# A change to a kernel

A Trainium2 kernel in raw Bass. Each change is traced through the code before it is run; then its result is given, and at the end why.

## The inputs

From the reference program:

~~~python
D_MODEL = 1024
BATCH = 1
SEQ = 512
DEPTH = 1
D_CONV = D_MODEL
CONV_A_WIDTH = 3
EXPAND = 2
D_INNER = EXPAND * D_MODEL
HEAD_DIM = 64
N_HEADS = D_INNER // HEAD_DIM
N_GROUPS = 4
D_STATE = 128
SSD_CONV_WIDTH = 4
CHUNK = 128
D_XBC = D_INNER + 2 * N_GROUPS * D_STATE
D_FF = 2816
FFN_CONV_WIDTH = 3
N_IN = 2 * D_MODEL + 3 * D_CONV + D_INNER + D_XBC + N_HEADS
EPS = 1e-5
DT_MIN = 1e-3
DT_MAX = 1e-1
HGRN_KDIM = 128
HGRN_VDIM = 128
HGRN_HEADS = D_MODEL // HGRN_KDIM
HGRN_WIDTH = HGRN_HEADS * HGRN_KDIM
GLA_CHUNK = 64
SG_CHUNK = 128
SG_GROUP_CH = 128
SG_GROUPS = D_MODEL // SG_GROUP_CH
SG_WIDTH = SG_GROUPS * SG_GROUP_CH
IN_SPLITS = (HGRN_WIDTH, HGRN_WIDTH, HGRN_WIDTH, HGRN_WIDTH, HGRN_WIDTH,
             SG_WIDTH, SG_WIDTH, SG_WIDTH, D_MODEL, D_MODEL)
IN_WIDTH = 5 * HGRN_WIDTH + 3 * SG_WIDTH + 2 * D_MODEL
RMS_EPS = 1e-6
LN_EPS = 1e-5
LB_FLOOR = 1e-20
_drawn_inputs = setup_inputs
def setup_inputs(seed=0):
    out = dict(first_inputs(seed))
    for name, value in second_inputs(seed + 1).items():
        if name != "x":
            out[name + "_2"] = value
    return out
def setup_inputs(seed=0):
    import zlib
    import numpy as np
    out = dict(_drawn_inputs(seed))
    spreads = {}
    factors = {'ssd_conv_b': 3.712,
     'd_skip': 7.921,
     'ssd_norm_w': 5.303,
     'norm_ffn_w': 3.828,
     'ffn_conv_b': 5.904,
     'gnorm_w_2': 4.373,
     'ln_w_2': 6.084,
     'ln_b_2': 30.778,
     'b_s_2': 2.825}
    for name, (base, spread) in spreads.items():
        noise = np.random.default_rng([zlib.crc32(name.encode()), seed]).standard_normal(out[name].shape)
        drawn = base * np.exp(spread * noise) if base else spread * noise
        out[name] = __import__('jax').numpy.asarray(drawn.astype(out[name].dtype))
    for name, factor in factors.items():
        out[name] = (out[name] * factor).astype(out[name].dtype)
    return out
~~~

## The kernel

This version passes the check below. Parts that the changes do not touch are left out, as marked.

~~~python
from contextlib import ExitStack
import numpy as np
import concourse.bass as bass
from concourse import mybir
P = 128
T = 512
D = 1024
KT = D // P
D_INNER = 2 * D
HEADS = 32
HEAD_DIM = 64
GROUPS = 4
# ... lines 13 to 16 left out
NCH = T // P
# ... lines 18 to 24 left out
ACCS = 3
LEVELS = (64, 32, 16, 8, 4)
# ... lines 27 to 62 left out
def first_stream():
    keys = []
    for j in range(KT):
        keys += [("conv_c", j), ("conv_v", j), ("conv_b", j)]
    keys += [("dt", 0)]
    keys += [("gate_a", j) for j in range(KT)]
    keys += [("a_out", j) for j in range(KT)]
    keys += SSD_ZONE + S_OUT
    keys += [("o", j) for j in range(KT)]
    for j in range(FT):
        keys += [("up1", j), ("up3", j)]
    keys += [("down", j, part) for j in range(KT) for part in range(3)]
    return keys
BATCHES = [("vt", 0), ("vt", 1), ("it", 0)]
BATCH = {b: n for n, b in enumerate(BATCHES)}
PER_BATCH = 4
def batch_blocks(*batches):
    return [b + (m,) for b in batches for m in range(PER_BATCH)]
PROLOGUE = batch_blocks(*BATCHES[:2]) + [("f", 0), ("b", 0), ("q", 0)] + batch_blocks(BATCHES[2])
TURNED = 4
FILL = [
    [("u", 0), ("gb", 0), ("u", 1), ("gb", 1), ("u", 2)],
    [("u", 3), ("gb", 2), ("u", 4), ("gb", 3), ("gb", 4)],
    [("u", 5), ("gb", 5), ("u", 6), ("gb", 6), ("u", 7), ("gb", 7)],
    [("mb", 0), ("mb", 1), ("mb", 2), ("mb", 3)],
    [("mb", 4), ("mb", 5), ("mb", 6), ("mb", 7)],
    [("pb", 0), ("pb", 1), ("pb", 2), ("pb", 3)],
    [("pb", 4), ("pb", 5), ("pb", 6), ("pb", 7)],
    [("ma", j) for j in range(KT)],
]
MIXES = [[], [0, 1], [2, 3], [4, 5], [6, 7], [], [], []]
VISIT = [
    ([("gb", 0), ("gb", 1)], [("u", 0), ("u", 1)], []),
    ([("gb", 2), ("gb", 3)], [("u", 2), ("u", 3), ("u", 4)], []),
    ([("gb", 4), ("gb", 5), ("gb", 6)], [("u", 5), ("u", 6)], []),
    ([("gb", 7)], [("u", 7)], [("mb", 0), ("mb", 1), ("mb", 2)]),
    ([], [], [("mb", 3), ("mb", 4), ("mb", 5), ("mb", 6)]),
    ([], [], [("mb", 7)]),
    ([], [], []),
    ([], [], []),
]
def head_blocks(h):
    s = FILL[h]
    if h == KT - 1:
        return [("ga", h)] + s
    s = s[:1] + ([("i", h + 1)] if h + 1 >= TURNED else []) + s[1:]
    return [("f", h + 1), ("b", h + 1), s[0], s[1], ("q", h + 1), s[2], ("ga", h)] + s[3:]
STEPS = 20
def half_steps(h):
    n = 2 * len(head_blocks(h))
    if n == STEPS:
        return [[q] for q in range(STEPS)]
    assert n == STEPS - 2
    return [[q] for q in range(16)] + [[16, 17], [18, 19]]
# ... lines 117 to 127 stand in the diff
    out = [("roots",)]
    for h in range(KT):
        out += [("values", h)] if h >= TURNED else []
        out += [("keys", h, 0), ("keys", h, 1)]
        out += [("mix", j) for j in MIXES[h][1:]]
    return {k: n for n, k in enumerate(out)}
def fourth_uses():
    out = []
    for h in range(KT):
        if h:
            out += [("stat", h - 1)]
        out += [("mix", j) for j in MIXES[h][:1]] + [("state", h, 0), ("state", h, 1)]
    out += [("stat", KT - 1)]
    return {k: n for n, k in enumerate(out)}
TURN, FOURTH = turns(), fourth_uses()
EARLY, MIXED, FFN_ROWS, SECOND_EARLY, SECOND = range(5)
ROOTED = (MIXED, SECOND)
LATE = 2
def stream():
    keys = first_stream() + PROLOGUE
    for h in range(KT):
        keys += head_blocks(h)
    keys += [("pa", j) for j in range(KT)] + [("out", j) for j in range(KT)]
    return keys
STREAM = stream()
AT = {k: n for n, k in enumerate(STREAM)}
NBLK = len(STREAM)
assert len(AT) == NBLK
def tiles():
    order, out, n = {}, {}, 0
    for k in STREAM:
        if k[:2] not in order:
            order[k[:2]] = n
            n += 3 if k[:2] in BATCH else 1
        out[k] = order[k[:2]]
    return out
TILE = tiles()
def build(nc, x_in, wall, par_in, consts_in, masks_in, ws_in, bs_in, spill, running, decays, out):
    ctx = ExitStack()
    with ctx:
# ... lines 168 to 191 left out
        masks = fixed("masks", [P, len(LEVELS), T], U8)
# ... lines 193 to 231 left out
        Btok = place("Btok", [P, NCH, P], F32, t0 + 48 * K)
        sig_s = [place(f"sig_s{j}", [P, T], F32, at) for j, at in enumerate(
            [t0 + (48 + 2 * j) * K for j in range(4)] + [t0 + 32 * K, t0 + 34 * K, acum_at, acum_at + 2 * K])]
        early_high = place("early_high", [P, KT, T], F32R, t0 + 16 * K)
        early_low = place("early_low", [P, KT, T], F32R, t0 + 32 * K)
        y_low = place("y_low", [P, 2 * KT, T], F32R, act_at)
        f_high = place("f_high", [P, FT, T], F32R, F)
        f_low = place("f_low", [P, FT, T], F32R, F + 44 * K)
        h1_raw = place("h1_raw", [P, T], F32, F + 88 * K)
        h1_conv = place("h1_conv", [P, T], F32, F + 90 * K)
        h3_raw = place("h3_raw", [P, T], F32, F + 92 * K)
        sq = place("sq", [P, 2, T], F32, F + 94 * K)
        sq_b = place("sq_b", [P, 2, T], F32, F + 98 * K)
        rs = place("rs", [P, T], F32, F + 102 * K)
        sums_b = place("sums_b", [P, T], F32, F + 104 * K)
        scaled = place("scaled", [P, 2, T], F32, F + 106 * K)
        rs_square = place("rs_square", [P, T], F32, F + 113 * K)
        sq_first = place("sq_first", [P, KT, T], F32, F)
        rs_b = place("rs_b", [P, T], F32, tok_at)
        n_tmp = place("n_tmp", [P, T], F32, tok_at)
        zone = [F]
        def here(name, shape, dtype=F32):
            at = zone[0]
            zone[0] += -(-int(np.prod(shape[1:])) * 4 // 32) * 32
            return place(name, shape, dtype, at)
        VG = here("VG", [P, KT, T])
        bh_at = zone[0]
        GB = here("GB", [P, KT, T])
        b_high = place("b_high", [P, KT, T], F32R, bh_at)
        SA = place("SA", [P, KT, T], F32, bh_at)
        bl_at = zone[0]
        UG = here("UG", [P, KT, T])
        b_low = place("b_low", [P, KT, T], F32R, bl_at)
        n_high_rows = place("n_high_rows", [P, KT, T], F32R, bh_at)
        n_low_rows = place("n_low_rows", [P, KT, T], F32R, bl_at)
        ya_high = place("ya_high", [P, KT, T], F32R, bl_at)
        Ya = place("Ya", [P, KT, T], F32, x_at)
        ya_low = place("ya_low", [P, KT, T], F32R, x_at)
        ga_at = zone[0]
        AG = here("AG", [P, 2, 2, 2, T])
# ... lines 272 to 278 stand in the diff
        edge_q = here("edge_q", [P, 2, NCH - 1, P])
        Sd = here("Sd", [P, 2, NCH - 1, P])
        k_tok = here("k_tok", [P, NCH - 1, P])
        rsum = here("rsum", [P, T // BOTTOM])
        resets = here("resets", [P, T])
        sq_high = here("sq_high", [P, T], F32R)
        sq_low = here("sq_low", [P, T], F32R)
        mixed = here("mixed", [P, T])
        bs_row = here("bs_row", [P, KT, P])
        tots = here("tots", [P, 2, 2, NCH])
        dtot = here("dtot", [P, 2, NCH])
        ext = [sums[:], here("ext_back", [P, T + 8])]
        by_token = place("by_token", [P, 6, NCH], F32, F + 115 * K)
        r_tok, v_mean, v_squares, v_scale = by_token[:, 0], by_token[:, 3], by_token[:, 4], by_token[:, 5]
        end = (nc.sbuf_usable_end - NPAR * 4) // 64 * 64
        assert zone[0] <= end and F + 116 * K <= end, (zone[0], F, end)
        ps = [ctx.enter_context(nc.psum_tensor(f"bank{k}", [P, T], F32)) for k in range(8)]
        side = ps[ACCS:]
        landed = [sem(f"landed{s}") for s in range(RAW_RING)]
        hi_done, lo_done, block_done = sem("hi_done"), sem("lo_done"), sem("block_done")
        acc_free = [sem(f"acc_free{s}") for s in range(ACCS)]
        s_par, s_cst, s_masks, s_out = sem("s_par"), sem("s_cst"), sem("s_masks"), sem("s_out")
        s_x = [sem(f"s_x{k}") for k in range(KT)]
        s_norm = sem("s_norm")
        half_landed, hi_half, lo_half = [sem(f"half_landed{s}") for s in range(2)], sem("hi_half"), sem("lo_half")
        vstep, astep = sem("vstep"), sem("astep")
        s_init, s_fin = sem("s_init"), sem("s_fin")
        n_sq, n_sum, n_stat, n_root, n_prod = (sem(f"norm_{k}") for k in "sq sum stat root prod".split())
        s_moved, r_done, batch_done, batch_taken = sem("s_moved"), sem("r_done"), sem("batch_done"), sem("batch_taken")
        n_scaled, n_high, s_split = sem("norm_scaled"), sem("norm_high"), sem("s_split")
        a_used, a_split = sem("a_used"), sem("a_split")
        d_ln, d_acum, d_exp, d_done, d_turned, d_tok = (
            sem(f"dt_{k}") for k in "ln acum exp done turned tok".split())
        c_tap, c_silu = sem("conv_tap"), sem("conv_silu")
        s3_done, s3_free, st_done, st_taken, s_scaled = (
            sem(f"ssd_{k}") for k in "third third_free state state_taken scaled".split())
        s_min, s_exp, s_mat, s_y, s_ytaken = (sem(f"ssd_{k}") for k in "min exp mat y ytaken".split())
        s_decay, d_high = sem("s_decay"), sem("dt_high")
        s_rows, s_row = sem("ssd_rows"), [sem(f"ssd_row{k}") for k in range(4)]
        z_done, y_gated, g_sq, g_sum, g_root = (sem(k) for k in "z_done y_gated g_sq g_sum g_root".split())
# ... lines 319 to 329 left out
        x_diff, x_exp, x_pair, x_mm, x_put = (sem(f"hg_{k}") for k in "diff exp pair mm put".split())
# ... lines 331 to 352 left out
        def batch_bank(b, c):
            return ps[(TILE[b + (0,)] + c) % ACCS] if c < 3 else side[4 - BATCH[b] % 2]
# ... lines 355 to 364 left out
        def mix_bank(j):
            return side[2] if ("mix", j) in TURN else side[4]
# ... lines 367 to 370 left out
        def third_bank(use):
            return side[3 * (THIRD[use] % 2)]
# ... lines 373 to 375 left out
        def wait_for(eng, s, count):
            if count > 0:
                eng.wait_ge(s, count)
# ... lines 379 to 414 left out
        def _(pe):
# ... lines 416 to 472 left out
            def stat(n, both=False):
                pe.wait_ge(n_sum, KT * (n + 1))
                for part, total in enumerate((sums, sums_b)[:2 if both else 1]):
                    pe.matmul(side[part][:], ones, total[:], start=True, stop=True).then_inc(n_stat, 1)
            HALF = T // 2
            def last_block():
# ... lines 479 to 481 left out
                for half, acc in enumerate((bank(key), side[2])):
# ... lines 483 to 491 left out
            def last_stat(half):
                ts_ = slice(half * HALF, half * HALF + HALF)
                for count, s, total in ((3 * KT + KT - 1, n_sum, sums), (4 * KT + half, n_sq, sq[:, (KT - 1) % 2])):
                    pe.wait_ge(s, count)
                    ins = pe.matmul(side[half][:, 0:HALF], ones, total[:, ts_], start=s is n_sum, stop=s is n_sq)
                ins.then_inc(n_stat, 1)
            def turn(use, src, chunks):
                wait_for(pe, t_free, TURN[use])
                for n, c in enumerate(chunks):
                    ins = pe.transpose(side[2][:, n * P:(n + 1) * P], src[:, c * P:(c + 1) * P], ident)
# ... lines 502 to 524 left out
            def roots_by_token():
                pe.wait_ge(r_done, 1)
                for c in range(NCH):
                    ins = pe.matmul(side[2][:, c:c + 1], rs_b[:, c * P:(c + 1) * P], ident[:, 0:1], start=True, stop=True)
                ins.then_inc(t_done, 1)
            def token_sums():
                pe.wait_ge(s_ws, 16)
                for half in range(2):
                    ins = pe.matmul(side[half][:], ones, ws_t[:, half * KT // 2:(half + 1) * KT // 2].rearrange("p k t -> p (k t)"),
# ... lines 534 to 538 left out
            for _ in range(3):
                pe.matmul(side[1][:], conv_p[:, 0:P], conv_p[:], start=True, stop=True)
# ... lines 541 to 559 left out
            for j in range(3):
                for c in range(NCH):
                    k = j * NCH + c
                    ins = pe.transpose(side[0][:, k * HEADS:(k + 1) * HEADS], dtw[:, j, c * P:(c + 1) * P],
# ... lines 564 to 584 left out
            def new_states(g):
                pe.wait_ge(s_scaled, 4 * g + 4)
                pe.wait_ge(s3_free, THIRD[("b", g)] + 1)
                for c in range(NCH - 1):
                    if c == 0:
                        pe.matmul(third(("state", g))[:], Btok[:, c], xdec[:, c], start=True, stop=True).then_inc(s3_done, 1)
                    else:
                        wait_for(pe, s_ytaken, 4 * (g - 1) + 2 + c)
                        pe.matmul(side[2 * c][:], Btok[:, c], xdec[:, c], start=True, stop=True).then_inc(st_done, 1)
            def heads_y(g, j):
# ... lines 595 to 599 left out
                y = side[2 if j % 2 == 0 else 4]
# ... lines 601 to 633 left out
                if i == 20:
                    group_sum(g)
            for n, key in enumerate(SSD_ZONE):
                wblock(key, U)
                for g in range(GROUPS):
                    after(g, n - TEN * g)
            pair_blocks(("s_out", 0, 0), ("s_out", 1, 0), (y_high, y_low), y_split, 0, stop=False,
                        between=lambda: group_sum(GROUPS - 1))
            for key in S_OUT[2:]:
                half = key[2]
                wblock(key, (y_high, y_low), at=half * KT, start=half == 0, stop=half == 1,
                       ready=(y_split, KT) if key[1] == 0 else None)
            for j in range(KT):
                wblock(("o", j), (m_high, m_low), ready=None if j else (m_split, 0))
            pair_blocks(("up1", 0), ("up3", 0), U, s_split, KT * FFN_ROWS, between=lambda: stat(1))
            for j in range(1, FT):
                wblock(("up1", j), U)
                wblock(("up3", j), U)
            for j in range(KT):
                for part in range(3):
                    k0 = 0 if part < 2 else 3 * KT - FT
                    at = part * KT if part < 2 else FT - KT
                    wblock(("down", j, part), (f_high, f_low), k0=k0, first=k0, at=at, start=part == 0, stop=part == 2,
                           ready=None if j else (f_split, at))
            N = (n_high_rows, n_low_rows)
            for key in PROLOGUE:
                if key[0] == "vt":
                    batch(key, U, (s_split, KT * SECOND_EARLY) if key[1] == 0 else None)
                elif key[0] == "it":
                    batch(key, N)
                else:
                    wblock(key, N, ready=(s_split, KT * SECOND) if key == ("f", 0) else None)
                if key == ("vt", 0, 0):
                    stat(2, both=True)
                if key == ("vt", 0, 2):
                    roots_by_token()
                if key == ("b", 0):
                    token_sums()
            pe.wait_ge(s_moved, 16 * 8)
# ... lines 673 to 687 stand in the diff
                if h == 0 and d == 0:
                    wait_batch(pe, ("it", 0))
                pe.wait_ge(t_free, TURN[("keys", h, d)] + 1)
                for n in range(NCH - 1):
                    c = n if d == 0 else n + 1
                    ins = pe.matmul(side[4][:, n * P:(n + 1) * P], k_tok[:, n], values(h, c), start=True, stop=True)
                ins.then_inc(f4_done, 1)
            def mix(j):
                if j == 0:
                    pe.wait_ge(v_normed, NCH)
                    pe.wait_ge(s_ws, 16)
                if ("mix", j) in TURN:
                    wait_for(pe, t_free, TURN[("mix", j)])
                else:
                    wait_for(pe, f4_free, FOURTH[("mix", j)])
                for n in range(NCH):
                    cs = slice(n * P, (n + 1) * P)
                    ins = pe.matmul(mix_bank(j)[:, cs], VG[:, j, cs], ws_t[:, j], start=True, stop=True)
                ins.then_inc(t_done if ("mix", j) in TURN else f4_done, 1)
            def output(h):
                pe.wait_ge(x_put, NLEV * (h + 1))
                pe.wait_ge(f4_free, FOURTH[("state", h, 1)] + 1)
                pe.wait_ge(e_mul, 2 * h + 2)
                wait_for(pe, o_taken, h)
                for c in range(NCH):
                    cs = slice(c * P, (c + 1) * P)
                    o = side[3][:, cs]
                    pe.matmul(o, values(h, c), att[:, cs], start=True, stop=False)
                    if c > 0:
                        ins = pe.matmul(o, Sd[:, 0, c - 1], edge_q[:, 0, c - 1], start=False, stop=c == NCH - 1)
                    if c < NCH - 1:
                        ins = pe.matmul(o, Sd[:, 1, c], edge_q[:, 1, c], start=False, stop=True)
                ins.then_inc(o_mm, 1)
            def output_sum(h):
                pe.wait_ge(o_sq, h + 1)
                wait_for(pe, f4_free, FOURTH[("stat", h)])
                if h not in HALVED:
                    pe.matmul(side[4][:], ones, mixed[:], start=True, stop=True).then_inc(f4_done, 1)
                else:
                    pe.matmul(side[4][:], ones_r[:], sq_high[:], start=True, stop=False)
                    pe.matmul(side[4][:], ones_r[:], sq_low[:], start=False, stop=True).then_inc(f4_done, 1)
# ... lines 729 to 735 stand in the diff
                        wait_taken(pe, ("i", h))
                        turn(("values", h), R[:, 2], range(NCH))
                if q == 5:
                    pe.wait_ge(e_key, 2 * h + 1)
                    turn(("keys", h, 0), edge_k, range(NCH - 1))
                if q == 8:
                    state(h, 0)
                if q == 9:
                    pe.wait_ge(e_key, 2 * h + 2)
                    turn(("keys", h, 1), edge_k, range(1, NCH))
                if q == 14:
                    state(h, 1)
                for m, j in enumerate(MIXES[h]):
                    if q == MIX_STEPS[m]["mix"]:
                        mix(j)
                if q == 17:
                    output(h)
            for h in range(KT):
                blocks = head_blocks(h)
                steps = half_steps(h)
                for c, key in enumerate(blocks):
                    moving = (b_high, b_low) if key[0] == "pb" else U
                    if key == ("pb", 0):
                        pe.wait_ge(mx_split, KT)
                    wblock(key, moving)
                    for q in steps[2 * c] + steps[2 * c + 1]:
                        step(h, q)
            pair_blocks(("pa", 0), ("pa", 1), (ya_high, ya_low), ya_split, 0, between=lambda: output_sum(KT - 1), behind=0)
            for j in range(2, KT):
                wblock(("pa", j), (ya_high, ya_low))
            for j in range(KT - 1):
                wblock(("out", j), U, ready=None if j else (n_split, 0))
            last_block()
            last_stat(1)
        def lbcol(k, d, h):
            return lbc[:, k, d * KT + h:d * KT + h + 1]
        @block.scalar
        def _(act):
            link = Chain(act, astep)
# ... lines 775 to 831 left out
            power(rs, side[0][:], 1, 1.0 / D, eps[:, 0:1])
# ... lines 833 to 1008 left out
            for j in range(FT):
                ahead(("up1", j))
                if j == 0:
                    power(rs, side[0][:], 2, 1.0 / D, eps[:, 0:1])
# ... lines 1013 to 1030 left out
            link(act.activation(rs[:], side[0][:], ACT.Ln, scale=1.0 / D, bias=eps[:, 0:1]))
# ... lines 1032 to 1055 left out
            for key in PROLOGUE[2:8]:
# ... lines 1057 to 1059 left out
                if key == ("vt", 0, 2):
                    act.wait_ge(t_done, TURN[("roots",)] + 1)
                    act.activation(r_tok, side[2][:, 0:NCH], ACT.Copy).then_inc(t_free, 1)
                    act.wait_ge(t_free, TURN[("roots",)] + 1)
                if key[2] == PER_BATCH - 1:
                    evac_batch(key[:2])
            act.preload_act_table_set(LOG_SET)
            def gate_abs(h):
                g = AG[:, h % 2, :, 1]
                wait_taken(act, ("f", h))
                wait_taken(act, ("b", h))
                ks = [link.mark(act.activation(g[:, d], R[:, d], ACT.Abs)) for d in range(2)]
                for d in range(2):
                    link.until(ks[d])
                    ks[d] = link.mark(act.activation(g[:, d], g[:, d], ACT.Exp, scale=-1.0))
                return ks
            def gate_soft(h, ks):
                g = AG[:, h % 2, :, 1]
                for d in range(2):
                    link.until(ks[d])
                    act.activation(g[:, d], g[:, d], ACT.Ln, bias=1.0).then_inc(g_soft, 1)
            back = ext[1][:, 1:T + 1]
            def gate_floor(h):
                g = AG[:, h % 2, :, 1]
                ks = []
                for d, e in enumerate((ext[0], back)):
                    act.wait_ge(g_log, 2 * h + d + 1)
                    ks.append(link.mark(act.activation(e, g[:, d], ACT.Abs, bias=lbcol(4, d, h))))
                for d, e in enumerate((ext[0], back)):
                    link.until(ks[d])
                    ks[d] = link.mark(act.activation(e, e, ACT.Exp, scale=-1.0))
                return ks
            def gate_low(h, ks):
                for d, e in enumerate((ext[0], back)):
                    link.until(ks[d])
                    act.activation(e, e, ACT.Ln, scale=lbcol(5, d, h), bias=lbcol(5, d, h)).then_inc(g_low, 1)
            def place_of(key):
                name, j = key
                if key == ("ga", KT - 1):
                    return Q[:, 0]
                return {"mb": VG, "gb": GB, "u": UG, "ma": SA}[name][:, j] if name not in ("f", "b", "i", "q", "ga") else (
                    Q[:, j % 2] if name == "q" else R[:, ("f", "b", "i", "ga").index(name)])
            def level_exp(h, n):
                if h >= KT:
# ... lines 1104 to 1110 stand in the diff
                ahead(key)
                before = PROLOGUE[c - 1]
                if before[0] in ("f", "b", "q"):
                    evac(before, place_of(before))
                if key == ("f", 0):
                    v_square(0)
                    v_square(1)
                if key == ("b", 0):
                    v_square(2)
                    v_square(3)
                    link(act.activation(v_scale, v_squares, ACT.Ln, scale=1.0 / D, bias=eps[:, 2:3]))
                    act.activation(v_scale, v_scale, ACT.Exp, scale=-0.5).then_inc(v_dev, 1)
                if key == ("q", 0):
                    gate_soft(0, gate_abs(0))
                if key == ("it", 0, 0):
                    gate_low(0, gate_floor(0))
                    wait_taken(act, ("q", 0))
                    act.activation(Q[:, 0], Q[:, 0], ACT.Silu).then_inc(visit, 1)
                    act.preload_act_table_set(LOG_SET)
                if key == ("it", 0, 2):
                    level_exp(0, 0)
                    level_exp(0, 1)
                if key == ("it", 0, 3):
                    act.wait_ge(s_spill, 16 * KT // 2)
                    evac_batch(("it", 0))
            def rstd_of(h):
                act.wait_ge(f4_done, FOURTH[("stat", h)] + 1)
                act.activation(mixed[:], side[4][:], ACT.Ln, scale=1.0 / (P * P), bias=eps[:, 1:2]).then_inc(f4_free, 1)
                act.wait_ge(f4_free, FOURTH[("stat", h)] + 1)
                act.activation(mixed[:], mixed[:], ACT.Exp, scale=-0.5, bias=eps[:, 3:4]).then_inc(o_rstd, 1)
            def end_of_head(h):
                silu, gelu, sigmoid = VISIT[h]
                direct = head_blocks(h)[7]
                def through(key, func):
                    at = place_of(key)
                    if key == direct or key[0] == "ga" and h < KT - 1:
                        if key[0] == "mb":
                            wait_mixed(act, key[1])
                        evac(key, at, func)
                        wait_taken(act, key)
                    else:
                        wait_taken(act, key)
                        link(act.activation(at, at, func))
                if h < KT - 1:
                    through(("q", h + 1), ACT.Silu)
                through(("ga", h), ACT.Silu)
                for key in silu:
                    through(key, ACT.Silu)
                for key in gelu:
                    through(key, ACT.Gelu_apprx_tanh)
                for key in sigmoid:
                    through(key, ACT.Sigmoid)
                act.sem_inc(visit, 1)
                act.preload_act_table_set(LOG_SET)
            def key_copy(h, d):
                act.wait_ge(t_done, TURN[("keys", h, d)] + 1)
                if d == 1:
                    act.wait_ge(f4_done, FOURTH[("state", h, 0)] + 1)
                elif h > 0:
                    act.wait_ge(f4_done, FOURTH[("state", h - 1, 1)] + 1)
                act.activation(k_tok[:].rearrange("p c t -> p (c t)"), side[2][:, 0:(NCH - 1) * P], ACT.Copy).then_inc(t_free, 1)
            def at_step(h, q, state):
                g, a, tot = AG[:, h % 2, :, 1], AG[:, h % 2, :, 0], tots[:, h % 2]
# ... lines 1174 to 1184 stand in the diff
                    for c in range(NCH - 1):
                        cs = slice(c * P, (c + 1) * P)
                        ins = act.activation(edge_k[:, cs], a[:, 0, cs], ACT.Exp, scale=-1.0, bias=tot[:, 0, c:c + 1])
                    ins.then_inc(e_key, 1)
                if q == 6:
                    key_copy(h, 0)
                    act.activation(edge_k[:, P:], a[:, 1, P:], ACT.Exp).then_inc(e_key, 1)
                if q == 7 and gate:
                    state["abs"] = gate_abs(h + 1)
                if q == 8 and gate:
                    gate_soft(h + 1, state["abs"])
                if q == 9 and gate:
                    state["floor"] = gate_floor(h + 1)
                if q == 10 and gate:
                    gate_low(h + 1, state["floor"])
                if q == 11:
                    key_copy(h, 1)
                    act.activation(edge_q[:, 0].rearrange("p c t -> p (c t)"), g[:, 0, P:], ACT.Exp).then_inc(e_exp, 1)
                if q == 12:
                    for c in range(NCH - 1):
                        cs = slice(c * P, (c + 1) * P)
                        ins = act.activation(edge_q[:, 1, c], g[:, 1, cs], ACT.Exp, scale=-1.0, bias=tot[:, 1, c:c + 1])
                    ins.then_inc(e_exp, 1)
                if q == 16:
                    end_of_head(h)
                if q == 17:
                    level_exp(h + 1, 0)
                if q == 18:
                    level_exp(h + 1, 1)
                if q == 19:
                    act.wait_ge(o_mm, h + 1)
                    wait_for(act, mx_split, sum(len(m) for m in MIXES[:h + 1]))
                    if h not in HALVED:
                        act.activation(mixed[:], side[3][:], ACT.Square).then_inc(o_sq, 1)
                    else:
                        link(act.activation(mixed[:], side[3][:], ACT.Square))
                        act.activation(sq_high[:], mixed[:], ACT.Copy).then_inc(o_high, 1)
            def late(h, key):
                if key[0] == "ga":
                    return h < KT - 1
# ... lines 1225 to 1252 left out
            for half in range(2):
# ... lines 1254 to 1258 left out
                link(act.activation(rs[:, ts_], side[half][:, 0:T // 2], ACT.Ln, scale=1.0 / D, bias=eps[:, 1:2]))
                act.activation(rs[:, ts_], rs[:, ts_], ACT.Exp, scale=-0.5).then_inc(n_root, 1)
        @block.vector
        def _(dve):
# ... lines 1263 to 1355 left out
            for j in range(KT):
# ... lines 1357 to 1373 left out
                if j == LATE:
                    dve.wait_ge(s_masks, 16)
                    link(cp(masks[:], masks_f[:]))
# ... lines 1377 to 1399 left out
            cp(tok[:].rearrange("p a c h -> p (a c h)"), side[0][:, 0:3 * NCH * HEADS]).then_inc(d_tok, 1)
# ... lines 1401 to 1447 left out
            def states(g):
                heads = slice(8 * g, 8 * g + 8)
                dve.wait_ge(s3_free, THIRD[("state", g)] + 1)
                for k in range(1, NCH - 1):
# ... lines 1452 to 1455 left out
                    tt(xdec[:, k], xdec[:, k], side[2 * k][:], ALU.add).then_inc(st_taken, 1)
# ... lines 1457 to 1471 left out
            def take_y(g, j):
                dve.wait_ge(s_y, 8 * g + 2 * j + 2)
                y = Y[:, 4 * g + j]
                stt(y, y, pcol("d_skip", 4 * g + j), side[2 if j % 2 == 0 else 4][:], ALU.mult, ALU.add).then_inc(s_ytaken, 1)
# ... lines 1476 to 1594 left out
            tt(rs_b[:], rs_b[:], side[1][:], ALU.mult).then_inc(n_prod, 1)
# ... lines 1596 to 1616 left out
            def biases():
                dve.wait_ge(s_bs, 16)
                dve.wait_ge(bs_done, 1)
                for j in range(KT):
                    at = j % (KT // 2) * P
                    ins = stt(bs_row[:, j], side[j // (KT // 2)][:, at:at + P], pcol("ln_b_2", j), bs_row[:, j], ALU.mult, ALU.add)
# ... lines 1623 to 1631 left out
                    for k in range(2, 6):
                        scale_row(k)
                if key == ("f", 0):
                    means()
                    scale_row(6)
                    scale_row(7)
                if key == ("b", 0):
                    normed(0)
                    normed(1)
                if key == ("q", 0):
                    normed(2)
                    normed(3)
            def halves(t, h):
                return t.rearrange("p (b u t) -> p b u t", u=2, t=h)
            def gate_log(h):
                g, a = AG[:, h % 2, :, 1], AG[:, h % 2, :, 0]
                ks = []
                for d in range(2):
                    dve.wait_ge(g_soft, 2 * h + d + 1)
                    ks.append(link.mark(stt(g[:, d], R[:, d], 0.0, g[:, d], ALU.min, ALU.subtract)))
                for d in range(2):
                    link.until(ks[d])
                    tt(a[:, d], g[:, d], R[:, d], ALU.subtract).then_inc(g_log, 1)
            back = ext[1][:, 1:T + 1]
            def gate_sums(h, d):
                g, a, tot = AG[:, h % 2, :, 1], AG[:, h % 2, :, 0], tots[:, h % 2]
                e = back if d else ext[0]
                dve.wait_ge(g_low, 2 * h + d + 1)
                link(stt(e, g[:, d], lbcol(3, d, h), e, ALU.max, ALU.add))
                if d == 0:
                    link(dve.tensor_tensor_scan(g[:, 0], resets[:], e, 0.0, ALU.mult, ALU.add))
                    cp(tot[:, 0], g[:, 0, P - 1::P])
                    link(stt(a[:, 0], g[:, 0], lbcol(1, 0, h), a[:, 0], ALU.subtract, ALU.subtract))
                else:
                    link(dve.tensor_tensor_scan(g[:, 1], ext[1][:, 0:T], resets[:], 0.0, ALU.add, ALU.mult))
                    tt(tot[:, 1], g[:, 1, P - 1::P], e[:, P - 1::P], ALU.add)
                    link(stt(a[:, 1], a[:, 1], lbcol(1, 1, h), g[:, 1], ALU.add, ALU.add))
            def two(x, at, step, w):
                return bass.AP(x.tensor, x.offset + at, [x.ap[0], [step, 2], [2 * w, T // (2 * w)], [1, w]])
            def diff(h, n):
# ... lines 1672 to 1679 stand in the diff
                        ag = AG[:, h % 2, d]
                        first, step = (0, T + w) if d == 0 else (w, T - w)
                        ref = bass.AP(ag.tensor, ag.offset + T + (w - 1 if d == 0 else w),
                                      [ag.ap[0], [0, 2], [2 * w, T // (2 * w)], [0, w]])
                        a, b = (two(ag, first, step, w), ref) if d == 0 else (ref, two(ag, first, step, w))
                        ins = tt(two(x, first, step, w), a, b, ALU.subtract)
                    ins.then_inc(x_diff, 1)
                else:
                    a, g = (AG[:, h % 2, 0 if n else 1, k].rearrange("p (b t) -> p b t", t=BOTTOM) for k in range(2))
                    link(tt(rsum[:], g[:, :, 1], g[:, :, 2], ALU.add))
                    mid = rsum[:].rearrange("p (b o) -> p b o", o=1).to_broadcast([P, T // BOTTOM, BOTTOM])
                    stt(x[:, 0].rearrange("p (b t) -> p b t", t=BOTTOM), mid, -0.5, a, ALU.mult, ALU.add)
                    stt(x[:, 1].rearrange("p (b t) -> p b t", t=BOTTOM), mid, -0.5, g, ALU.mult, ALU.add).then_inc(x_diff, 1)
            def pair(h, n):
                if h >= KT:
                    return
                at = NLEV * h + n
# ... lines 1697 to 1703 stand in the diff
                dve.wait_ge(x_mm, at + 1)
# ... lines 1705 to 1717 stand in the diff
            link(dve.memset(ext[1][:, 0:1], 0.0))
            link(dve.memset(resets[:], 1.0))
            link(dve.memset(resets[:, 0::P], 0.0))
            gate_log(0)
            for key in PROLOGUE[11:]:
                ahead(key)
                if key == ("it", 0, 0):
                    gate_sums(0, 0)
                if key == ("it", 0, 1):
                    gate_sums(0, 1)
                    diff(0, 0)
                if key == ("it", 0, 2):
                    diff(0, 1)
                    biases()
                if key == ("it", 0, 3):
                    pair(0, 0)
            def take_output(h):
                dve.wait_ge(o_rstd, h + 1)
                dve.wait_ge(visit, h + 2)
                y = Ya[:, h]
                link(stt(y, side[3][:], pcol("gnorm_w_2", 0), mixed[:], ALU.mult, ALU.mult))
                tt(y, y, R[:, 3] if h < KT - 1 else Q[:, 0], ALU.mult).then_inc(o_taken, 1)
            def low_squares(h):
                dve.wait_ge(o_high, HALVED.index(h) + 1)
                tt(sq_low[:], mixed[:], sq_high[:].bitcast(F32), ALU.subtract).then_inc(o_sq, 1)
            def split_output(h):
                dve.wait_ge(o_taken, h + 1)
                split(Ya[:, h], ya_high[:, h], ya_low[:, h], ya_split)
            def states(h, d):
                dve.wait_ge(f4_done, FOURTH[("state", h, d)] + 1)
                dve.wait_ge(e_tot, h + 1)
                order = (0, 1, 2) if d == 0 else (2, 1, 0)
                for k, n in enumerate(order):
                    st = side[4][:, n * P:(n + 1) * P]
                    if k == 0:
                        ins = cp(Sd[:, d, n], st)
                    else:
                        c = n if d == 0 else n + 1
                        ins = stt(Sd[:, d, n], Sd[:, d, order[k - 1]], dtot[:, d, c:c + 1], st, ALU.mult, ALU.add)
                    if k < 2:
                        link(ins)
                ins.then_inc(f4_free, 1)
            def at_step(h, q):
                gate = h + 1 < KT
                if q == 1 and h - 1 in HALVED:
                    low_squares(h - 1)
                for n in PAIRS_AT.get(q, ()):
                    pair(h, n)
                for n in DIFFS_AT.get(q, ()):
# ... lines 1767 to 1773 stand in the diff
                if q == 9:
                    states(h, 0)
                if q == 11 and gate:
                    gate_sums(h + 1, 0)
                if q == 13 and gate:
                    gate_sums(h + 1, 1)
                if q == 16:
                    states(h, 1)
                if q == 14:
                    dve.wait_ge(e_exp, 2 * h + 2)
                    for d in range(2):
                        eq = edge_q[:, d].rearrange("p c t -> p (c t)")
                        tt(eq, eq, Q[:, h % 2, P:] if d == 0 else Q[:, h % 2, 0:T - P], ALU.mult).then_inc(e_mul, 1)
                if q == 16:
                    diff(h + 1, 0)
                if q == 17:
                    diff(h + 1, 1)
                if q == 19:
                    pair(h + 1, 0)
                for m, j in enumerate(MIXES[h]):
                    if q == MIX_STEPS[m]["gate"]:
                        dve.wait_ge(visit, h + 1)
                        link(tt(UG[:, j], UG[:, j], GB[:, j], ALU.mult))
                    if q == MIX_STEPS[m]["finish"]:
                        wait_mixed(dve, j)
                        free, n = (t_free, TURN[("mix", j)]) if ("mix", j) in TURN else (f4_free, FOURTH[("mix", j)])
                        stt(mixed[:].rearrange("p (c t) -> p c t", c=NCH), mix_bank(j).rearrange("p (c t) -> p c t", c=NCH),
                            pcol("ln_w_2", j), bs_row[:, j:j + 1].to_broadcast([P, NCH, P]), ALU.mult, ALU.add).then_inc(free, 1)
                        dve.wait_ge(free, n + 1)
                        link(tt(mixed[:], mixed[:], UG[:, j], ALU.mult))
                        split(mixed[:], b_high[:, j], b_low[:, j], mx_split)
                        dve.wait_ge(mx_split, j + 1)
                if h == KT - 1 and q in (4, 5, 6, 8, 10, 11, 13):
                    split_output((4, 5, 6, 8, 10, 11, 13).index(q))
            def take_b(key):
                j = key[1]
                wait_block(dve, key)
                dve.wait_ge(visit, 7 if j == KT - 1 else 6)
                wait_taken(dve, ("mb", j))
# ... lines 1813 to 1848 left out
            for half in range(2):
                ts_ = slice(half * T // 2, half * T // 2 + T // 2)
                dve.wait_ge(n_root, 5 + half)
                for k in range(KT):
                    stt(X2[:, k, ts_], X2[:, k, ts_], pcol("final_norm_w_2", k), rs[:, ts_], ALU.mult, ALU.mult).then_inc(s_fin, 1)
                    if half == 0 and k == 0:
                        last_row(1, side[2])
# ... lines 1856 to 1903 left out
    def cut(m, at, k0=0):
# ... lines 1905 to 1910 left out
        at = (V2 if name == "vt" else I2) + j * T
# ... lines 1912 to 1929 left out
def kernel(**inputs):
# ... lines 1931 to 1947 left out
    arrays = {
# ... lines 1949 to 1952 left out
        "masks": level_masks(),
# ... lines 1954 to 1965 left out
~~~

## The check

Each version is built for the chip and then run in the instruction-level simulator with its race detector on. The run must end, and the outputs must be finite and agree with the reference within bounds. A version can fail by a data race, a semaphore race, a deadlock, NaN or inf, wrong values, a read of memory that it has not written, or a refusal by the build. The simulator fills memory that was never written with NaN and refuses most reads of bytes that still belong to an earlier tile.

## Change 1, to the kernel above

~~~diff
--- before.py
+++ after.py
@@ -117,11 +117,13 @@
 def block_steps(h):
     steps = half_steps(h)
     return [(steps[2 * c][0], steps[2 * c + 1][-1]) for c in range(len(head_blocks(h)))]
-LEVELS_AT = {0: (0,), 4: (1, 2), 9: (3, 4), 14: (5, 6)}
+LEVELS_AT = {4: (0, 1, 2), 9: (3, 4), 14: (5, 6)}
 NLEV = 7
-DIFFS_AT = {0: (2,), 4: (3,), 6: (4,), 9: (5,), 11: (6,)}
+LEVEL_BANK = (0, 0, 1, 0, 1, 0, 1)
+FREE_BEHIND = (0, 0, 0, 2, 3, 4, 5)
+DIFFS_AT = {0: (2,), 3: (3,), 6: (4,), 9: (5,), 11: (6,)}
 PAIRS_AT = {0: (1,), 2: (2,), 6: (3,), 8: (4,), 11: (5,), 13: (6,)}
-PUTS_AT = {2: (0,), 6: (1,), 7: (2,), 11: (3,), 12: (4,), 15: (5, 6)}
+PUTS_AT = {6: (0, 1), 7: (2,), 11: (3,), 12: (4,), 15: (5, 6)}
 HALVED = range(KT - 1)
 MIX_STEPS = (dict(gate=2, mix=4, finish=7), dict(gate=10, mix=14, finish=18))
 def turns():
@@ -272,7 +274,7 @@
         X2 = place("X2", [P, KT, T], F32, ga_at)
         R = here("R", [P, 4, T])
         Q = here("Q", [P, 2, T])
-        XL = here("XL", [P, 3, 2, T])
+        XL = here("XL", [P, 4, 2, T])
         squares = XL[:, 2].rearrange("p a t -> p (a t)")
         att = here("att", [P, T])
         edge_k = place("edge_k", [P, T], F32, tok_at)
@@ -673,15 +675,15 @@
             def level(h, n):
                 at = NLEV * h + n
                 pe.wait_ge(x_pair, at + 1)
-                wait_for(pe, x_put, at - 1)
+                wait_for(pe, x_put, FREE_BEHIND[n] + NLEV * h)
                 half = P // 2
                 for c in range(NCH):
                     for e in range(2):
                         keys = slice(c * P + half * e, c * P + half * e + half)
                         other = e if n != 1 else 1 - e
                         to = slice(c * P + half * other, c * P + half * other + half)
-                        ins = pe.matmul(side[at % 2][half * e:half * e + half, to], XL[:, at % 3, 0, keys],
-                                        XL[:, at % 3, 1, to], start=True, stop=True)
+                        ins = pe.matmul(side[LEVEL_BANK[n]][half * e:half * e + half, to], XL[:, at % 4, 0, keys],
+                                        XL[:, at % 4, 1, to], start=True, stop=True)
                 ins.then_inc(x_mm, 1)
             def state(h, d):
                 wait_for(pe, f4_free, FOURTH[("state", h, d)])
@@ -729,7 +731,7 @@
             def step(h, q):
                 for n in LEVELS_AT.get(q, ()):
                     level(h, n)
-                if q == 1:
+                if q == 3:
                     if h:
                         output_sum(h - 1)
                     if h >= TURNED:
@@ -1104,7 +1106,7 @@
                     return
                 at = NLEV * h + n
                 act.wait_ge(x_diff, at + 1)
-                x = XL[:, at % 3]
+                x = XL[:, at % 4]
                 act.activation(x[:, 0], x[:, 0], ACT.Exp, scale=1.0 if n == 0 else -1.0)
                 act.activation(x[:, 1], x[:, 1], ACT.Exp, scale=-1.0 if n == 0 else 1.0).then_inc(x_exp, 1)
             for c, key in enumerate(PROLOGUE[8:], 8):
@@ -1174,11 +1176,11 @@
                 gate = h + 1 < KT
                 for n in DIFFS_AT.get(q, ()):
                     level_exp(h, n)
-                if q == 2 and h > 0:
+                if q == 4 and h > 0:
                     rstd_of(h - 1)
                 if q == 1:
                     act.activation(dtot[:], tot, ACT.Exp).then_inc(e_tot, 1)
-                if q == 2 and h >= TURNED:
+                if q == 4 and h >= TURNED:
                     act.wait_ge(t_done, TURN[("values", h)] + 1)
                     act.activation(Ya[:, h], side[2][:], ACT.Copy).then_inc(t_free, 1)
                 if q == 3:
@@ -1672,8 +1674,8 @@
                 if h >= KT:
                     return
                 at = NLEV * h + n
-                x = XL[:, at % 3]
-                wait_for(dve, x_mm, at - 2)
+                x = XL[:, at % 4]
+                wait_for(dve, x_mm, at - 3)
                 if 0 < n < NLEV - 1:
                     w = LEVELS[n - 1]
                     for d in range(2):
@@ -1697,7 +1699,7 @@
                 dve.wait_ge(x_exp, at + 1)
                 if n == 0:
                     dve.wait_ge(visit, h + 1)
-                x = XL[:, at % 3, 1]
+                x = XL[:, at % 4, 1]
                 tt(x, x, Q[:, h % 2], ALU.mult).then_inc(x_pair, 1)
             def put(h, n):
                 at = NLEV * h + n
@@ -1705,13 +1707,13 @@
                 if n == 0:
                     wait_for(dve, o_mm, h)
                 wait_for(dve, x_put, at)
-                scores, attc = (t.rearrange("p (c t) -> p c t", c=NCH) for t in (side[at % 2][:], att[:]))
+                scores, attc = (t.rearrange("p (c t) -> p c t", c=NCH) for t in (side[LEVEL_BANK[n]][:], att[:]))
                 if n == 0:
                     tt(attc, scores, cst[:, 3:4].to_broadcast([P, NCH, P]), ALU.mult).then_inc(x_put, 1)
                 elif n < NLEV - 1:
-                    dve.copy_predicated(att[:], masks[:, n - 1], side[at % 2][:]).then_inc(x_put, 1)
+                    dve.copy_predicated(att[:], masks[:, n - 1], side[LEVEL_BANK[n]][:]).then_inc(x_put, 1)
                 else:
-                    ahead_of = XL[:, at % 3, 0]
+                    ahead_of = XL[:, at % 4, 0]
                     link(tt(ahead_of.rearrange("p (c t) -> p c t", c=NCH), scores,
                             cst[:, 4:5].to_broadcast([P, NCH, P]), ALU.mult))
                     tt(att[:], att[:], ahead_of, ALU.add).then_inc(x_put, 1)
@@ -1767,7 +1769,7 @@
                     diff(h, n)
                 for n in PUTS_AT.get(q, ()):
                     put(h, n)
-                if q == 3 and h > 0:
+                if q == 5 and h > 0:
                     take_output(h - 1)
                 if q == 8 and gate:
                     gate_log(h + 1)
~~~

### Trace

1. The hunks in order.
- Schedule tables: `LEVELS_AT` moves level 0 from step 0 to step 4. `DIFFS_AT` moves diff 3 from 4 to 3. `PUTS_AT` moves put 0 from 2 to 6. `LEVEL_BANK` and `FREE_BEHIND` are new.
- `XL` grows from 3 to 4 slots.
- `level` changes its `x_put` wait, its PSUM bank and its XL slot.
- PE `output_sum` and the values turn move from step 1 to 3.
- ACT `level_exp` uses slot `at % 4`. `rstd_of` and the values copy move from step 2 to 4.
- `diff` uses slot `at % 4` and waits `x_mm >= at - 3`. `pair` and `put` get the new slot, and `put` the new bank.
- `take_output` moves from step 3 to 5.

2. XL slots. `diff(h, n)` writes slot `at % 4`, last used by level `at - 4`, whose matmul is complete at `x_mm = at - 3`. The new wait is exactly that. At h=0: diffs 0 to 3 need no wait, diff 4 waits for 1, diff 6 for 3. At h=1: diff 0 is at=7, waits for 4, slot 3, last used by level 3. The scratch `ahead_of` in put 6 is row 0 of slot `(7h+6) % 4`, read by level 6 before `x_mm` reaches `7h+7`, which put 6 waits for. Its next writer is diff `7h+10`, later on the same DVE queue and behind a wait for `7h+7`. Put 6's final add only reads the scratch, and DVE passes a `link` wait, on the `rsum` add of `diff(h + 1, 0)`, between that read and diff `7h+10`. This closes.

3. `squares = XL[:, 2]`. The alias keeps its slot index; slot 2 is first taken by `diff(0, 2)` at step 0 of head 0, after the prologue's `v_square` work. That order is the same as with three slots, where `2 % 3` is also 2. The extra slot adds 2*512*4 = 4096 bytes per partition. `F`, hence the total against `end`, is in left-out lines, so the sum cannot be formed.

4. Could the new waits deadlock? PE step 4 needs `x_pair` up to 7h+3: pair 0 at DVE step 19 of the previous head (or prologue), pair 1 at step 0, pair 2 at step 2. None waits for level 0 of this head. `diff(h, 3)` at step 3 waits `x_mm >= 7h`, the previous head's last level. `diff(h, 4)` at step 6 waits for 7h+1, level 0 at PE step 4. No cycle appears.

5. The moved normalisation. PE `output_sum(h-1)` at step 3 precedes `mix` at step 4, matching `FOURTH`, which puts stat before the first mix. ACT `rstd_of` at 4 follows, and DVE `take_output` at 5 waits `o_rstd`. The first later DVE write of `mixed` is the mix finish at step 7. For values, the turn at step 3 precedes the keys turn at step 5, as `turns()` orders them; the ACT copy at 4 precedes `key_copy` at 6. `put(h, 0)` waits `o_mm >= h` before rewriting `att`. `side[3]` is read by `take_output` before `output(h)` at step 17, which waits `o_taken`. This closes.

6. Bank reuse for levels 2 to 6. Banks are 0,0,1,0,1,0,1. Level 3 (bank 0) waits `x_put >= 7h+2`, so puts 0 and 1 are done. Level 4 (bank 1) waits for 7h+3, put 2. Level 5 waits for 7h+4, put 3. Level 6 waits for 7h+5, put 4. Levels 0 to 2 wait for 7h, all of the previous head. For h=0 nothing is waited on, but `x_pair` is raised by `pair(0, 0)`, issued on DVE after `biases`, whose PSUM reads of banks 0 and 1 come first on that FIFO queue. This closes.

7. Levels 0 and 1 share bank 0. Do their outputs collide? With c=0, level 0 writes partitions 0-63 columns 0-63 and partitions 64-127 columns 64-127. Level 1 has `other = 1 - e`: partitions 0-63 columns 64-127 and partitions 64-127 columns 0-63. The writes are disjoint. All matmuls use `start=True, stop=True`, so nothing accumulates and a cleared written-bit costs nothing. These two writes by PE, both of one row tile, are in order.

8. Does put 0 read only level 0's quarters? No. `scores` is the whole `side[LEVEL_BANK[n]]` viewed as `[P, NCH, P]`, and `tt(attc, scores, cst[:, 3:4]...)` reads all 512 columns on all 128 partitions. The multiplication by the constant cannot limit the read. So put 0 reads the off-diagonal quarters that level 1 writes.

9. Is put 0 ordered against level 1? For h=0, `put(0, 0)` has `dve.wait_ge(x_mm, at + 1)`, that is 1, satisfied when level 0 ends. Its `o_mm` and `x_put` waits are for 0. On the other side `level(0, 1)` waits `x_pair >= 2` and `x_put` for `FREE_BEHIND[1] + 0` = 0, which is no wait. Neither side waits for the other. For h=3: put 0 waits `x_mm >= 22`, level 1 raises 23, and level 1 waits `x_put >= 21` while put 0 raises 22. The gap is the same in the middle and at h=7 (50 against 51, and 49 against 50).

10. Could another wait order them indirectly? On DVE step 6 before put 0: `pair(h, 3)` waits `x_exp >= 7h+4`, from ACT step 3, which depends on DVE's `diff(h, 3)` and no level of this head. `diff(h, 4)` waits `x_mm >= 7h+1` only. `take_output` at step 5 depends on `output_sum` at PE step 3, before the levels. Put 1, in the same step 6 list, waits for 7h+2, but it comes after put 0. ACT's `key_copy` at step 6 does follow PE step 5, yet DVE does not wait on it there. A block wait in the left-out `ahead` could order them only if DVE waited for the block PE runs after step 4; no printed line shows that.

11. In the earlier version levels 0 and 1 lay in alternating banks, so put 0 met no concurrent writer in its bank. Now a PE write and a DVE read of one bank may coincide. The Trainium skill's PSUM page says any pair of two engines on the same bank and quadrant at once raises a collision, even at disjoint columns. Here the bytes overlap as well.

12. Put 1 is sound: it waits for 7h+2, and level 3 waits for puts 0 and 1. The values that put 0 takes from the off-diagonal quarters are presumably masked, so the arithmetic might survive. The unordered read and write remain.

13. Forecast: the strongest fault is `put(h, 0)` reading all of `side[0]` after level 0 while `level(h, 1)` writes half of it, with no semaphore between them. It is first met in head 0. Slots, the other banks and the moved steps hold. The left-out weight waits and the space total are the remaining doubt.

Verdict before the run: it fails with a data race (chance of passing: 13 in 100).

### Result

The version failed with a data race.

~~~text
PsumBankConflict: PSUM bank conflict (core 0): DVE READ(bank3) and the earlier PE WRITE(bank3) both use PSUM bank 3, partitions 0-31, and nothing orders them: the earlier instruction is PE instruction #5099 and engine DVE is only synchronized with PE instructions through #5092.
Prior Instruction I-6447 :  PE Matmult out=[dt.float32@bank3_set+448:[[512, 64], [1, 64]]] in=[dt.float32@XL_143_set+1984:[[4096, 128], [1, 64]], dt.float32@XL_143_set+1408:[[4096, 128], [1, 64]]] start_tensor_calc=True stop_tensor_calc=True tile_size=(128, 64) tile_position=(0, 0) 
Current Instruction I-14457 : DVE TensorTensor wait:S[hg_mm]>=1 out=[dt.float32@att_144_set:[[512, 128], [1, 512]]] in=[dt.float32@bank3_set:[[512, 128], [1, 512]], dt.float32@cst_56_set+384:[[640, 128], [0, 4], [1, 128]]] op=AluOpType.mult  update:S[hg_put]++1
~~~

## Trying a fix

Step 9 found this fault. In head 0, PE #5099 is level 1's seventh of eight matmuls (`c = 3`, `e = 0`, offset 448). `S[hg_mm]>=1` reaches only level 0's last, #5092. `put(h, 0)` must count level 1's increment too.

~~~diff
--- before.py
+++ after.py
@@ -1704,5 +1704,5 @@
             def put(h, n):
                 at = NLEV * h + n
-                dve.wait_ge(x_mm, at + 1)
+                dve.wait_ge(x_mm, at + (2 if n == 0 else 1))
                 if n == 0:
                     wait_for(dve, o_mm, h)
~~~

Put 0 now waits for `7h+2`, so both writers of `side[0]` have finished. Level 1 needs only `pair(h, 1)` and the previous head's puts, so no cycle arises; level 3 already waits for puts 0 and 1. The message shows `XL` allocated with four slots, which settles the space total. The remaining risk is a hidden fault around the moved normalisation or values copy, where evacuation lines are left out. That risk looks small. Chance of passing: 87 in 100.

The patched version passed the check.

The run confirms that counting level 1's increment before put 0 closes the conflict in the check; the patched version was not run on a chip. The patch cures the fault and keeps the moved schedule, the four `XL` slots and the shared bank. It gives up only put 0 running beside level 1; put 1, next in the same step, already waited for that count.

## Why change 1 failed

The deciding rule, from the message and the Trainium skill's PSUM page, is that a PE write and a DVE read of one bank and quadrant need an order between them, disjoint columns or not. Before the change `side[at % 2]` kept levels 0 and 1 in different banks, and level 2 waited for put 0 through `wait_for(pe, x_put, at - 1)`. By that page an actual overlap on a chip raises `PSUM_COLLISION` and can corrupt the read; the failing version was not run on one.

The trace in hindsight. The forecast was right. Step 9 decided it, and its values for heads 3 and 7 recount correctly; steps 7 and 8 supplied the two footprints that overlap. Step 10 left open whether the left-out `ahead` orders the pair; the message settles that nothing does. Step 3's open space total is settled by the build having produced a program, and by the patched version, which keeps four slots. Step 12's "presumably masked" was a guess, since the contents of `cst` are left out. In the patched version put 0 still reads level 1's quarters, and the outputs agree with the reference; no values of the failing run are shown.

To carry over. When two matmul groups write one PSUM bank and the second is not ordered after the first's reader, check that the reader is ordered after the second group's writes in every 32-partition quadrant that it reads, since disjoint columns within a quadrant do not separate PE writes from another engine's read.
